# A change to a kernel

A Trainium2 kernel in Tile. Each change is traced through the code before it is run; then its result is given, and at the end why.

## The inputs

From the reference program:

~~~python
D_MODEL = 1024
BATCH = 1
SEQ = 512
DEPTH = 1
ROPE_THETA = 10000.0
NORM_EPS = 1e-6
GN_EPS = 1e-5
RET_HEADS = 4
RET_DK = 64
RET_DV = 128
RET_CHUNK = 128
NSA_HEADS = 8
NSA_KV_HEADS = 2
NSA_DK = 64
NSA_GROUP = NSA_HEADS // NSA_KV_HEADS
CMP_BLOCK = 32
CMP_STRIDE = 16
CMP_HID = 256
SLC_BLOCK = 64
SLC_TOPK = 16
SLC_LOCAL = 2
WINDOW = 512
NSA_QBLOCK = 128
SEL_BIG = 1e9
NEG = -1e30
D_RET = RET_HEADS * RET_DV
D_NSA = NSA_HEADS * NSA_DK
D_MIX = D_RET + D_NSA
RET_QK = RET_HEADS * RET_DK
NSA_KV = NSA_KV_HEADS * NSA_DK
NSA_GATES = 3 * NSA_HEADS
SPLITS = [RET_QK, RET_QK, D_RET, D_RET, D_NSA] + [NSA_KV] * 6 + [NSA_GATES]
IN_COLS = sum(SPLITS)
D_FF = 2816
CONV_WIDTH = 3
kernel_name = 'hybrid_retention_nsa_convffn_sandwich'
_drawn_inputs = setup_inputs
def setup_inputs(seed: int = 0) -> dict:
    key = jax.random.key(seed)
    ks = jax.random.split(key, 20)
    L = DEPTH
    def nrm(k, shape, scale):
        return jax.random.normal(k, shape, jnp.float32) * scale
    def gain(k, shape):
        return 1.0 + 0.02 * jax.random.normal(k, shape, jnp.float32)
    return {
        'x': nrm(ks[0], (BATCH, SEQ, D_MODEL), 1.0),
        'norm_mix_pre': gain(ks[1], (L, D_MODEL)),
        'w_in': nrm(ks[2], (L, D_MODEL, IN_COLS), D_MODEL ** -0.5),
        'ret_gn_w': gain(ks[3], (L, D_RET)),
        'cmp_k_pos': nrm(ks[4], (L, CMP_BLOCK, NSA_DK), 0.02),
        'cmp_k_w1': nrm(ks[5], (L, CMP_BLOCK * NSA_DK, CMP_HID), (CMP_BLOCK * NSA_DK) ** -0.5),
        'cmp_k_w2': nrm(ks[6], (L, CMP_HID, NSA_DK), CMP_HID ** -0.5),
        'cmp_v_pos': nrm(ks[7], (L, CMP_BLOCK, NSA_DK), 0.02),
        'cmp_v_w1': nrm(ks[8], (L, CMP_BLOCK * NSA_DK, CMP_HID), (CMP_BLOCK * NSA_DK) ** -0.5),
        'cmp_v_w2': nrm(ks[9], (L, CMP_HID, NSA_DK), CMP_HID ** -0.5),
        'w_out': nrm(ks[10], (L, D_MIX, D_MODEL), D_MIX ** -0.5),
        'norm_mix_post': gain(ks[11], (L, D_MODEL)),
        'norm_ffn_pre': gain(ks[12], (L, D_MODEL)),
        'ffn_w_up': nrm(ks[13], (L, D_MODEL, 2 * D_FF), D_MODEL ** -0.5),
        'ffn_conv': nrm(ks[14], (L, CONV_WIDTH, 2 * D_FF), CONV_WIDTH ** -0.5),
        'ffn_w_down': nrm(ks[15], (L, D_FF, D_MODEL), D_FF ** -0.5),
        'norm_ffn_post': gain(ks[16], (L, D_MODEL)),
    }
def setup_inputs(seed=0):
    import zlib
    import numpy as np
    out = dict(_drawn_inputs(seed))
    spreads = {}
    factors = {'ret_gn_w': 3.929,
     'cmp_k_pos': 64.0,
     'cmp_v_pos': 6.579,
     'norm_mix_post': 3.439,
     'norm_ffn_pre': 3.483,
     'norm_ffn_post': 17.482}
    for name, (base, spread) in spreads.items():
        noise = np.random.default_rng([zlib.crc32(name.encode()), seed]).standard_normal(out[name].shape)
        drawn = base * np.exp(spread * noise) if base else spread * noise
        out[name] = __import__('jax').numpy.asarray(drawn.astype(out[name].dtype))
    for name, factor in factors.items():
        out[name] = (out[name] * factor).astype(out[name].dtype)
    return out
~~~

## The kernel

This version passes the check below.

~~~python
from contextlib import ExitStack
import numpy as np
import concourse.bacc as bacc
import concourse.bass as bass
import concourse.tile as tile
from concourse import mybir
F32 = mybir.dt.float32
F32R = mybir.dt.float32r
AF = mybir.ActivationFunctionType
ALU = mybir.AluOpType
AX = mybir.AxisListType
P = 128
D = 1024
S = 512
NT = 4
KT = 8
DFF = 2816
NF = DFF // P
NCMP = 31
NEG = -1e30
RH = 4
GELU_C = 0.7978845608028654
ORDER = (0, 1, 2, 3)
FILL = (14, 15, 16)
SCALE = "AD"
def _rope_tables(pos, dim):
    inv = 1.0 / (10000.0 ** (np.arange(0, dim, 2, dtype=np.float32) / np.float32(dim)))
    ang = pos.astype(np.float32)[:, None] * inv.astype(np.float32)[None, :]
    c, s = np.cos(ang).astype(np.float32), np.sin(ang).astype(np.float32)
    return np.concatenate([c, c], 1), np.concatenate([-s, s], 1)
class _Pack:
    def __init__(self):
        self.parts, self.off, self.n = [], {}, 0
    def add(self, name, a):
        a = np.ascontiguousarray(a, dtype=np.float32).reshape(P, -1)
        self.off[name] = (self.n, a.shape[1])
        self.parts.append(a)
        self.n += a.shape[1]
    def array(self):
        return np.ascontiguousarray(np.concatenate(self.parts, 1))
def _constants():
    pk = _Pack()
    pk.add("ident", np.eye(P))
    c, s = _rope_tables(np.arange(S), 64)
    pk.add("C", c.reshape(NT, P, 64).transpose(1, 0, 2))
    pk.add("S", s.reshape(NT, P, 64).transpose(1, 0, 2))
    i = np.arange(P)
    tri = np.zeros((P, S))
    tri[:, S - P:] = np.where(i[None, :] <= i[:, None], 0.0, NEG)
    pk.add("mask", tri)
    pk.add("rmask", np.where(i[:, None] <= i[None, :], 1.0, 0.0))
    end = np.arange(32) * 16 + 31
    tok = np.arange(S).reshape(NT, P).T
    ok = end[None, None, :] <= tok[:, :, None]
    pk.add("cadd", np.where(ok, 0.0, NEG))
    pk.add("cmul", np.where(ok, 1.0, 0.0))
    gam = 1.0 - 2.0 ** (-5.0 - np.arange(RH, dtype=np.float64))
    pk.add("ks", gam[None, :] ** (-(i[:, None] + 1.0)) / 8.0)
    xi = gam[None, :] ** (i[:, None] + 1.0)
    pk.add("xi", xi)
    pk.add("xi2", xi * xi)
    pk.add("gC", np.stack([np.repeat(gam[2 * p:2 * p + 2] ** 128.0, 64) for p in range(2)], 1))
    cc, cs = _rope_tables(np.tile(end, 4), 64)
    pk.add("Cc", cc)
    pk.add("Sc", cs)
    return pk
def _layout(inp):
    f = lambda n: np.asarray(inp[n])
    x = f("x")[0]
    d = {"x": np.ascontiguousarray(x)}
    d["xT"] = np.ascontiguousarray(x.T.reshape(4, 2, P, S).transpose(0, 2, 1, 3))
    w = f("w_in")[0]
    o = np.cumsum([0, 256, 256, 512, 512, 512, 128, 128, 128, 128, 128, 128, 24])
    rq, rk, rv, rg, nq, kcm, vcm, ksl, vsl, kwn, vwn, ng = [w[:, o[i]:o[i + 1]] for i in range(12)]
    def kpack(m, n):
        k, c = m.shape
        return np.ascontiguousarray(m.reshape(k // (P * n), n, P, c).transpose(0, 2, 1, 3))
    for name, cols in (("w_rg", [rg]), ("w_k", [ksl, kwn, kcm, vcm]), ("w_v", [vsl, vwn, ng]),
                       ("w_nq", [nq]), ("w_rqk", [rq, rk]), ("w_rv", [rv])):
        d[name] = kpack(np.concatenate(cols, 1), 2)
    for kv in "kv":
        m = f(f"cmp_{kv}_w1")[0].reshape(2, 16, 64, 256).transpose(0, 2, 1, 3).reshape(P, 16, 256)
        d[f"w1{kv}"] = np.ascontiguousarray(m.reshape(P, 4, 4, 256).transpose(1, 0, 2, 3))
    wo = f("w_out")[0]
    ret = wo[:512]
    nsa = wo[512:].reshape(2, 2, 2, 64, D).transpose(0, 2, 1, 3, 4).reshape(512, D)
    wo = np.concatenate([ret, nsa], 0)
    d["wo0"] = kpack(wo[:, :512], 2)
    d["wo1"] = kpack(wo[:, 512:], 2)
    up = f("ffn_w_up")[0].reshape(KT, P, 2, NF, P)
    d["wup"] = np.ascontiguousarray(up.transpose(3, 2, 1, 0, 4))
    d["wdn"] = np.ascontiguousarray(f("ffn_w_down")[0].reshape(NF, P, 1, D))
    d["bcast"] = np.stack([f("norm_mix_post")[0], f("norm_ffn_pre")[0], f("norm_ffn_post")[0]], 0)
    d["gnw"] = np.ascontiguousarray(f("ret_gn_w"))
    d["nw"] = np.ascontiguousarray(f("norm_mix_pre")[0].reshape(KT, P).T)
    sm = _Pack()
    pos = np.stack([f(f"cmp_{kv}_pos")[0].reshape(2, 16, 64).transpose(0, 2, 1).reshape(P, 16) for kv in "kv"], 1)
    sm.add("pos", pos)
    sm.add("cw", f("ffn_conv")[0].reshape(3, 2 * NF, P).transpose(2, 1, 0))
    for kv in "kv":
        sm.add(f"w2{kv}", f(f"cmp_{kv}_w2")[0].reshape(2, P, 64).transpose(1, 0, 2))
    d["small"] = sm.array()
    cn = _constants()
    d["consts"] = cn.array()
    return d, sm.off, cn.off
PE, ACT, DVE, POOL, SP = "tensor", "scalar", "vector", "gpsimd", "sync"
WAIT = {PE: (0, 197, 197, 197, 100), ACT: (275, 34, 142, 195, 100), DVE: (210, 150, 127, 160, 100),
        POOL: (205, 61, 60, 95, 100), SP: (160, 160, 160, 160, 0)}
WAIT = {a: dict(zip((PE, ACT, DVE, POOL, SP), w)) for a, w in WAIT.items()}
OUTS = ("out", "accum_out", "ap")
class _Op:
    __slots__ = ("idx", "alts", "rank", "deps", "nwait", "users", "news", "tiles", "start", "end", "eng", "ready", "gelu")
class _Plan:
    def __init__(self, nc):
        self.nc, self.ops, self.slots, self.hist, self.order_of = nc, [], {}, {}, {}
        self.rank = 0
    def engine(self, *names):
        plan = self
        class proxy:
            def __getattr__(self, method):
                return lambda *a, **k: plan.record(names, method, a, k)
        return proxy()
    def tile(self, pool, shape, dt, name, tag, bufs):
        t = pool.tile(shape, dt, name=name, tag=tag, bufs=bufs)
        self.slots[t.tensor.name] = (tag, bufs)
        return t
    @staticmethod
    def region(ap):
        row = ap.ap[0][0]
        p0, f0 = divmod(ap.offset, row) if row else (0, ap.offset)
        parts = ((1 << ap.ap[0][1]) - 1) << p0
        if bass.MemoryType.PSUM in str(ap.space):
            return 1, 1
        offs = np.array([f0])
        for st, n in ap.ap[1:]:
            if st:
                offs = (offs[:, None] + st * np.arange(n)[None, :]).reshape(-1)
        bits = np.zeros(int(offs.max()) + 1, np.uint8)
        bits[offs] = 1
        return parts, int.from_bytes(np.packbits(bits, bitorder="little").tobytes(), "little")
    def record(self, names, method, a, k):
        return self.add({n: (method, a, k) for n in names})
    def add(self, alts):
        op = _Op()
        method, a, k = next(iter(alts.values()))
        op.idx, op.rank = len(self.ops), (self.rank, len(self.ops))
        op.alts = {n: (*x, self.cost(n, *x)) for n, x in alts.items()}
        op.gelu = next((x for x in list(a) + list(k.values()) if x in (AF.Gelu_apprx_tanh, AF.Exp, AF.Tanh)), None)
        op.deps, op.users, op.news, op.tiles = {}, [], [], set()
        acc = [(x, i == 0 or n in OUTS) for i, (n, x) in enumerate([(str(i), x) for i, x in enumerate(a)] + list(k.items()))
               if isinstance(x, bass.AP)]
        for ap, w in acc:
            name = ap.tensor.name
            if name not in self.slots:
                continue
            op.tiles.add(name)
            if name not in self.hist:
                self.hist[name] = []
                op.news.append(name)
                self.order_of[name] = len(self.order_of)
            pm, fm = self.region(ap)
            keep = []
            for e in self.hist[name]:
                j, w2, pm2, fm2 = e
                hit = pm & pm2 and fm & fm2
                if hit and (w or w2) and j != op.idx:
                    op.deps[j] = op.deps.get(j, False) or (w2 and not w)
                if not (w and hit and not (pm2 & ~pm) and not (fm2 & ~fm)):
                    keep.append(e)
            keep.append((op.idx, w, pm, fm))
            self.hist[name] = keep
        self.ops.append(op)
        return op
    @staticmethod
    def cost(eng, method, a, k):
        size = lambda ap: int(np.prod([n for _, n in ap.ap[1:]]))
        aps = [x for x in list(a) + list(k.values()) if isinstance(x, bass.AP)]
        n = max(size(x) for x in aps[:2]) if len(aps) > 1 else size(aps[0])
        psum = any(bass.MemoryType.PSUM in str(x.space) for x in aps)
        ptr = [x for x in aps[1:] if size(x) == 1]
        if method == "dma_start":
            return 475.0
        if method == "memset":
            return 60 + n / 2.0
        if eng == PE:
            if method == "transpose":
                return 110.0
            m, n = size(a[1]), size(a[2])
            if a[1].dtype == F32:
                return max(4 * n / 2.4, 2 * m / 1.2) + 4
            return max(n / 2.4 + 3, m / 1.2)
        if eng == ACT:
            return (52 if psum else 93) + 0.834 * n + 93 * len(ptr)
        if eng == DVE:
            if method == "reciprocal":
                return 60 + 8.4 * n
            if method in ("tensor_scalar", "tensor_copy") and not psum:
                return 62 + n / 1.92 + 65 * len(ptr)
            return 69 + n / 0.96 + (60 * len(ptr) if method == "scalar_tensor_tensor" else 0)
        if k.get("op") == ALU.pow:
            return 400 + 140.0 * n
        return 70 + (2.25 if method == "tensor_tensor" else 3.5) * n
    def schedule(self):
        ops = self.ops
        users = {}
        for op in ops:
            for t in op.tiles:
                users[t] = users.get(t, 0) + 1
        queue, free = {}, {}
        for op in ops:
            op.nwait = len(op.deps)
            op.ready = 560.0
            for j in op.deps:
                ops[j].users.append(op)
            for t in op.news:
                tag, bufs = self.slots[t]
                queue.setdefault(tag, []).append(t)
                free.setdefault(tag, [(0.0, SP)] * bufs)
        live = set()
        head = {tag: 0 for tag in queue}
        tend = {}
        clock = {PE: 0.0, ACT: 0.0, DVE: 0.0, POOL: 0.0, SP: 0.0}
        avail = {e: [] for e in clock}
        table, dma = None, 0.0
        order = []
        def release(op):
            for e in op.alts:
                avail[e].append(op)
        for op in ops:
            if not op.nwait:
                release(op)
        def slot(op, e):
            at = 0.0
            seen = {}
            for t in sorted(op.tiles - live, key=self.order_of.get):
                tag = self.slots[t][0]
                i = seen.get(tag, 0)
                q = queue[tag]
                if head[tag] + i >= len(q) or q[head[tag] + i] != t or i >= len(free[tag]):
                    return None
                f, by = free[tag][i]
                at = max(at, f + WAIT[by][e] if f else 0.0)
                seen[tag] = i + 1
            return at
        while len(order) < len(ops):
            best = None
            for e, now in clock.items():
                pick = None
                for op in avail[e]:
                    at = op.ready
                    if not op.tiles <= live:
                        s = slot(op, e)
                        if s is None:
                            continue
                        at = max(at, s)
                    at = max(at, now)
                    key = (at if at > now else now, op.rank)
                    if pick is None or key < pick[0]:
                        pick = (key, op, at)
                if pick and (best is None or pick[2] < best[2]):
                    best = (e, pick[1], pick[2])
            if best is None:
                raise RuntimeError("no operation can go next")
            e, op, at = best
            method, a, k, cost = op.alts[e]
            if e == ACT and op.gelu is not None:
                kind = op.gelu == AF.Gelu_apprx_tanh
                if table is not None and table != kind:
                    cost += 1283
                table = kind
            op.eng, op.start, op.end = e, at, at + cost
            clock[e] = op.end
            if method == "dma_start":
                nbytes = a[0].size() * 4 if callable(a[0].size) else a[0].size * 4
                dma = max(dma, op.end) + nbytes / 350.0
                op.end = dma + 2000
            for x in op.alts:
                avail[x].remove(op)
            for t in op.tiles - live:
                tag = self.slots[t][0]
                free[tag].pop(0)
                head[tag] += 1
            live |= op.tiles
            for t in op.tiles:
                users[t] -= 1
                tend[t] = max(tend.get(t, (0.0, SP)), (op.end, e))
                if not users[t]:
                    tag = self.slots[t][0]
                    free[tag].append(tend[t])
                    free[tag].sort()
            for u in op.users:
                for x in u.alts:
                    u.ready = max(u.ready, op.end + WAIT[e][x])
                u.nwait -= 1
                if not u.nwait:
                    release(u)
            order.append(op)
        self.order = order
        return order
    def emit(self, tc):
        _Plan.last = self
        with tc.manual_schedule():
            for op in self.schedule():
                method, a, k, _ = op.alts[op.eng]
                i = getattr(getattr(self.nc, op.eng), method)(*a, **k)
                op.ready = i.ins.name
def _body(ctx, tc, io, out, soff, coff):
    nc = tc.nc
    cp = ctx.enter_context(tc.tile_pool(name="cp", bufs=1))
    st = ctx.enter_context(tc.tile_pool(name="st", bufs=4))
    gp = ctx.enter_context(tc.tile_pool(name="gp", bufs=1))
    pp = ctx.enter_context(tc.tile_pool(name="pp", bufs=1, space=bass.MemoryType.PSUM))
    plan = _Plan(nc)
    pe, act, dve, pool, sync = (plan.engine(e) for e in (PE, ACT, DVE, POOL, SP))
    dve_pool = plan.engine(DVE, POOL)
    cnt = [0]
    def nm(s):
        cnt[0] += 1
        return f"{s}_{cnt[0]}"
    def s4(shape, dt=F32, n="s"):
        return plan.tile(gp, shape, dt, nm(n), "s4", 18)
    def k8(shape, dt=F32, n="k"):
        return plan.tile(gp, shape, dt, nm(n), "k8", 5)
    def s2(shape, dt=F32, n="t"):
        return plan.tile(gp, shape, dt, nm(n), "s2", 6)
    def f2(shape, dt=F32, n="t"):
        return plan.tile(gp, shape, dt, nm(n), "f2", 6)
    def pt(shape, dt=F32, n="P"):
        return plan.tile(gp, shape, dt, nm(n), "P", 8)
    def small(shape, dt=F32, n="ce"):
        return plan.tile(gp, shape, dt, nm(n), "ce", 4)
    def tiny(shape, n="y"):
        return plan.tile(gp, shape, F32, nm(n), "tiny", 16)
    def keep(shape, dt=F32, n="c"):
        n = nm(n)
        return plan.tile(cp, shape, dt, n, n, 1)
    def acc(n="acc"):
        return plan.tile(pp, [P, 512], F32, nm(n), "acc", 4)
    def mps(n="m"):
        return plan.tile(pp, [P, 512], F32, nm(n), "m", 3)
    def pvps(n="pv"):
        return plan.tile(pp, [P, 512], F32, nm(n), "pv", 1)
    def copy(o, i, scale=None, engs="A"):
        k = {} if scale is None else {"scale": scale}
        alts = {}
        if "A" in engs:
            alts[ACT] = ("activation", (o, i, AF.Copy), k)
        for c, e in (("D", DVE), ("P", POOL)):
            if c in engs and scale is None:
                alts[e] = ("tensor_copy", (o, i), {})
            elif c in engs:
                alts[e] = ("tensor_scalar", (o, i, scale, None), {"op0": ALU.mult})
        plan.add(alts)
    def f(ap):
        return ap.bitcast(F32)
    taken = [0]
    def nextw(src, a, b, eng=dve, wide=False):
        raw = plan.tile(st, [P, a, b], F32, nm("raw"), "raw", 2)
        first = taken[0] == 0
        parts = [slice(q, q + 1) for q in range(a)] if first else [slice(0, a)]
        taken[0] += 1
        for q in parts:
            (act if first and q.start == 0 else sync).dma_start(raw[:, q], src[:, q])
        if wide:
            both = k8([P, 2, a, b], F32R, "wb")
            wh, wl = both[:, 0], both[:, 1]
        else:
            wh = plan.tile(st, [P, a, b], F32R, nm("wh"), "wh", 3)
            wl = plan.tile(st, [P, a, b], F32R, nm("wl"), "wl", 3)
        for q in parts:
            copy(wh[:, q], raw[:, q], engs="AD" if first else "A")
            eng.tensor_tensor(wl[:, q], raw[:, q], f(wh[:, q]), op=ALU.subtract)
        return wh, wl
    sm = keep([P, io["small"].shape[1]], F32, "sm")
    xh, xl = [], []
    nw = keep([P, KT], F32, "nw")
    mhalf = keep([P, 8], F32, "mhalf")
    pool.memset(mhalf, -0.5)
    act.activation(tiny([P, 8], "warm"), mhalf, AF.Exp)
    warm = keep([P, 512], mybir.dt.bfloat16, "warm")
    dve.memset(warm, 0.0)
    wps = pvps("warm")
    for _ in range(10):
        pe.matmul(wps, warm[:, 0:P], warm, start=True, stop=True)
    cn = keep([P, io["consts"].shape[1]], F32, "cn")
    def load_x(j):
        raw = s4([P, 2, S], n="xraw")
        for a in range(2):
            sync.dma_start(raw[:, a, :], io["xT"][j, :, a, :])
            if j == 0 and a == 0:
                sync.dma_start(nw, io["nw"])
        h, l = s4([P, 2, S], F32R, "xh"), s4([P, 2, S], F32R, "xl")
        for a in range(2):
            sc = nw[:, 2 * j + a:2 * j + a + 1]
            copy(h[:, a, :], raw[:, a, :], scale=sc)
            dve.scalar_tensor_tensor(l[:, a, :], raw[:, a, :], sc, f(h[:, a, :]), op0=ALU.mult, op1=ALU.subtract)
        xh.append(h)
        xl.append(l)
    def C(name):
        o, n = coff[name]
        return cn[:, o:o + n]
    def M(name):
        o, n = soff[name]
        return sm[:, o:o + n]
    ident = C("ident")
    ropeC = C("C").rearrange("p (t d) -> p t d", t=NT)
    ropeS = C("S").rearrange("p (t d) -> p t d", t=NT)
    gnw = keep([P, 512], F32, "gnw")
    def rsqrt(o, var, n):
        pool.tensor_tensor(o, var, mhalf[:, :n], op=ALU.pow)
    ss = keep([P, 4], F32, "ss")
    rstd = keep([P, 4], F32, "rstd")
    nrstd = keep([P, 4], F32, "nrstd")
    hrstd = keep([P, 4], F32, "hrstd")
    ksr = keep([P, 4, RH], F32, "ksr")
    def input_squares():
        for t in range(NT):
            raw = s4([P, D], n="xnat")
            sync.dma_start(raw, io["x"][t * P:(t + 1) * P, :])
            act.activation(raw, raw, AF.Square, accum_out=ss[:, t:t + 1])
    def input_norm():
        sync.dma_start(cn, io["consts"])
        sync.dma_start(sm, io["small"])
        sync.dma_start(gnw, io["gnw"].to_broadcast([P, 512]))
        dve.tensor_scalar(ss, ss, 1.0 / D, 1e-6, op0=ALU.mult, op1=ALU.add)
        rsqrt(rstd, ss, 4)
        dve.tensor_scalar(nrstd, rstd, -1.0, None, op0=ALU.mult)
        dve.tensor_scalar(hrstd, rstd, 0.5, None, op0=ALU.mult)
        dve.tensor_tensor(ksr, rstd.unsqueeze(2).to_broadcast([P, 4, RH]),
                          C("ks").unsqueeze(1).to_broadcast([P, 4, RH]), op=ALU.mult)
    def mm3(o, ah, al, bh, bl, start, stop):
        pe.matmul(o, ah, bh, start=start, stop=False)
        pe.matmul(o, ah, bl, start=False, stop=False)
        pe.matmul(o, al, bh, start=False, stop=stop)
    class Chunk:
        def __init__(self, src, lh, ll, ncols, evac):
            self.src, self.lh, self.ll, self.n, self.evac = src, lh, ll, ncols, evac
            self.acc = [acc() for _ in range(NT)]
        def part(self, js, each=None, wide=False):
            W = {j: nextw(self.src[j], 2, self.n, wide=wide) for j in js}
            if 3 in js:
                order = [(j, a, t) for t in range(NT) for j in js for a in range(2)]
            else:
                order = [(j, a, t) for j in js for a in range(2) for t in range(NT)]
            for j, a, t in order:
                wh, wl = W[j]
                ts = slice(t * P, (t + 1) * P)
                mm3(self.acc[t][:, :self.n], self.lh[j][:, a, ts], self.ll[j][:, a, ts], wh[:, a, :], wl[:, a, :],
                    j == 0 and a == 0, j == 3 and a == 1)
                if j == 3 and a == 1:
                    self.evac(t, self.acc[t])
        def run(self):
            for j in range(4):
                self.part([j])
    def rope(o, xr, nh, t, outdup=False, split=None, eng=dve):
        temp = f2
        ct = ropeC[:, t, :].unsqueeze(1)
        st_ = ropeS[:, t, :].unsqueeze(1)
        a = f2([P, nh, 64], n="ra")
        b = f2([P, nh, 64], n="rb")
        eng.tensor_tensor(a, xr, ct.to_broadcast([P, nh, 64]), op=ALU.mult)
        eng.tensor_tensor(b[:, :, 0:32], xr[:, :, 32:64], st_[:, :, 0:32].to_broadcast([P, nh, 32]), op=ALU.mult)
        eng.tensor_tensor(b[:, :, 32:64], xr[:, :, 0:32], st_[:, :, 32:64].to_broadcast([P, nh, 32]), op=ALU.mult)
        if outdup:
            eng.tensor_tensor(o, a.unsqueeze(2).to_broadcast([P, nh, 2, 64]),
                              b.unsqueeze(2).to_broadcast([P, nh, 2, 64]), op=ALU.add)
        elif split:
            for i, o in enumerate(split):
                eng.tensor_tensor(o.rearrange("p (h d) -> p h d", h=4), a[:, 4 * i:4 * i + 4, :],
                                  b[:, 4 * i:4 * i + 4, :], op=ALU.add)
        else:
            eng.tensor_tensor(o, a, b, op=ALU.add)
    def transpose4(bank, src):
        m = bank("tp").rearrange("p (a b) -> p a b", a=4)
        for q in range(4):
            pe.transpose(m[:, q, :], src(q), ident)
        return m
    G = []
    def ev_rg(t, a):
        g = G[0][:, t, :]
        th = f2([P, 512], n="th")
        act.activation(th, a, AF.Tanh, scale=hrstd[:, t:t + 1])
        copy(g, a, scale=hrstd[:, t:t + 1])
        dve.scalar_tensor_tensor(g, th, 1.0, g, op0=ALU.add, op1=ALU.mult)
        dve_pool.tensor_tensor(g, g, gnw, op=ALU.mult)
    KH, KL = k8([P, 4, S], F32R, "KH"), k8([P, 4, S], F32R, "KL")
    TC = [k8([P, 16, 2, 2, 32], F32R, "Tc") for _ in range(2)]
    for kv in range(2):
        pool.memset(f(TC[kv][64:128, :, :, :, 31:32]), 0.0)
    pos = M("pos").rearrange("p (a j) -> p a j", a=2)
    kbuf, qbuf = [None] * NT, [None] * NT
    def ev_k(t, a):
        xr = pt([P, 4, 64], n="xr")
        copy(xr, a[:, 0:256].rearrange("p (h d) -> p h d", h=4), scale=rstd[:, t:t + 1])
        kcd = pt([P, 4, 2, 64], n="kcd")
        copy(kcd, a[:, 256:512].rearrange("p (h d) -> p h d", h=4).unsqueeze(2).to_broadcast([P, 4, 2, 64]),
             scale=rstd[:, t:t + 1])
        kbuf[t] = xr, kcd
    def post_k(t):
        ts = slice(t * P, (t + 1) * P)
        xr, kcd = kbuf[t]
        kd = f2([P, 4, 2, 64], n="kd")
        rope(kd, xr, 4, t, outdup=True)
        m = transpose4(mps, lambda q: kd[:, q, :, :].rearrange("p a d -> p (a d)"))
        copy(KH[:, :, ts], m)
        dve.tensor_tensor(KL[:, :, ts], m, f(KH[:, :, ts]), op=ALU.subtract)
        m = transpose4(mps, lambda q: kcd[:, q, :, :].rearrange("p a d -> p (a d)"))
        U = f2([P, 4, 8, 16], n="U")
        mv = m.rearrange("p (kv g) (n j) -> p kv (g n) j", kv=2, j=16)
        Uv = U.rearrange("p (kv g) n j -> p kv (g n) j", kv=2)
        for kv in range(2):
            dve.tensor_tensor(Uv[:, kv], mv[:, kv], pos[:, kv, :].unsqueeze(1).to_broadcast([P, 16, 16]), op=ALU.add)
        for kv in range(2):
            for half in range(2):
                n0, u0 = 8 * t - half, 0
                if n0 < 0:
                    n0, u0 = 0, 1
                n1 = 8 * t + 8 - half
                r = slice(64 * half, 64 * half + 64)
                src = U[r, 2 * kv:2 * kv + 2, u0:8, :]
                hi = TC[kv][r, :, 0, :, n0:n1].rearrange("p j g n -> p g n j")
                lo = TC[kv][r, :, 1, :, n0:n1].rearrange("p j g n -> p g n j")
                copy(hi, src)
                dve.tensor_tensor(lo, src, f(hi), op=ALU.subtract)
    VV = [s4([P, 2, 4, 2, 64], F32R, "VV") for _ in range(2)]
    igates = keep([P, NT, 3, 8], F32, "igates")
    def ev_v(t, a):
        av = a[:, 0:256].rearrange("p (h d) -> p h d", h=4)
        v = VV[t // 2][:, t % 2]
        copy(v[:, :, 0, :], av, scale=rstd[:, t:t + 1])
        dve.scalar_tensor_tensor(v[:, :, 1, :], av, rstd[:, t:t + 1], f(v[:, :, 0, :]), op0=ALU.mult, op1=ALU.subtract)
        g = igates[:, t].rearrange("p a b -> p (a b)")
        act.activation(g, a[:, 256:280], AF.Exp, scale=nrstd[:, t:t + 1])
        dve.tensor_scalar(g, g, 1.0, None, op0=ALU.add)
    TQ = [s4([P, 4, 2, P], F32R, "TQ") for _ in range(NT)]
    def ev_nq(t, a):
        xr = pt([P, 8, 64], n="xr")
        copy(xr, a.rearrange("p (h d) -> p h d", h=8), scale=rstd[:, t:t + 1])
        qbuf[t] = xr
    def post_nq(t):
        qn = f2([P, 8, 64], n="qn")
        rope(qn, qbuf[t], 8, t)
        m = transpose4(mps, lambda q: qn[:, 2 * q:2 * q + 2, :].rearrange("p a d -> p (a d)"))
        for e in range(2):
            r = slice(64 * e, 64 * e + 64)
            z = slice(64 - 64 * e, 128 - 64 * e)
            copy(TQ[t][r, :, e, :], m[r])
            dve.tensor_tensor(TQ[t][z, :, e, :], m[r], f(TQ[t][r, :, e, :]), op=ALU.subtract)
    KC = keep([P, 2, 64], F32R, "KC")
    VC = keep([P, 2, 4, 2, 64], F32R, "VC")
    pool.memset(f(VC), 0.0)
    cbank = []
    def compress_mm(kv, j4):
        if len(cbank) <= kv:
            cbank.append((mps if kv else pvps)("cacc"))
        a = cbank[kv][:, 0:256]
        wh, wl = nextw(io["w1v" if kv else "w1k"][j4], 4, 256, eng=dve_pool)
        for jj in range(4):
            j = 4 * j4 + jj
            lhs = TC[kv][:, j].rearrange("p a g n -> p (a g n)")
            pe.matmul(a, lhs, wh[:, jj, :], start=j == 0, stop=False)
            pe.matmul(a, lhs, wl[:, jj, :], start=False, stop=j == 15)
    def compress():
        tmp = f2([64, 512], n="ctmp")
        hid = f2([64, 512], n="hid")
        u = f2([64, 512], n="cu")
        for kv in range(2):
            c = slice(256 * kv, 256 * kv + 256)
            copy(tmp[:, c], cbank[kv][64:128, 0:256])
            dve.tensor_tensor(hid[:, c], cbank[kv][0:64, 0:256], tmp[:, c], op=ALU.add)
        dve.tensor_tensor(u, hid, hid, op=ALU.mult)
        dve.tensor_scalar(u, u, 0.044715, 1.0, op0=ALU.mult, op1=ALU.add)
        dve.tensor_tensor(u, u, hid, op=ALU.mult)
        act.activation(u, u, AF.Tanh, scale=GELU_C)
        dve.scalar_tensor_tensor(hid, u, 1.0, hid, op0=ALU.add, op1=ALU.mult)
        m = mps("hT")
        for q in range(4):
            pe.transpose(m[:, q * 64:q * 64 + 64], hid[:, q * P:(q + 1) * P], ident[:64, :64])
        hk = f2([P, 2, 64], n="hidT")
        dve.tensor_scalar(hk.rearrange("p a n -> p (a n)"), m[:, 0:128], 0.5, None, op0=ALU.mult)
        hv = f2([P, 2, 2, 4, 32], n="hidT")
        for hc in range(2):
            src = m[:, 128 + hc * 64:192 + hc * 64].rearrange("p (g n) -> p g n", g=2)
            dve.tensor_scalar(hv[:, hc], src.unsqueeze(2).to_broadcast([P, 2, 4, 32]), 0.5, None, op0=ALU.mult)
        w2k, w2v = (M(n).rearrange("p (a d) -> p a d", a=2) for n in ("w2k", "w2v"))
        o = mps("kvc")
        for hc in range(2):
            pe.matmul(o[0:64, 0:64], hk[:, hc, :], w2k[:, hc, :], start=hc == 0, stop=hc == 1)
        for g in range(2):
            for hc in range(2):
                pe.matmul(o[:, 64 + g * 64:128 + g * 64], hv[:, hc, g].rearrange("p a n -> p (a n)"), w2v[:, hc, :],
                          start=hc == 0, stop=hc == 1)
        ra, rb = small([64, 64], n="ra"), small([64, 64], n="rb")
        cc, cs = C("Cc"), C("Sc")
        dve.tensor_tensor(ra, o[0:64, 0:64], cc[0:64], op=ALU.mult)
        dve.tensor_tensor(rb[:, 0:32], o[0:64, 32:64], cs[0:64, 0:32], op=ALU.mult)
        dve.tensor_tensor(rb[:, 32:64], o[0:64, 0:32], cs[0:64, 32:64], op=ALU.mult)
        kd = small([64, 2, 64], n="kcdup")
        dve.tensor_tensor(kd, ra.unsqueeze(1).to_broadcast([64, 2, 64]),
                          rb.unsqueeze(1).to_broadcast([64, 2, 64]), op=ALU.add)
        ov = o[:, 64:192].rearrange("p (g d) -> p g d", g=2)
        for h in range(4):
            r = slice(32 * h, 32 * h + 32)
            copy(VC[r, :, h, 0, :], ov[r])
            dve.tensor_tensor(VC[r, :, h, 1, :], ov[r], f(VC[r, :, h, 0, :]), op=ALU.subtract)
        m2 = mps("kcT")
        pe.transpose(m2[:, 0:64], kd.rearrange("p a d -> p (a d)"), ident[:64, :64])
        copy(KC[:, 0, :], m2[:, 0:64])
        dve.tensor_tensor(KC[:, 1, :], m2[:, 0:64], f(KC[:, 0, :]), op=ALU.subtract)
    y32 = [s4([P, 2, S], n="y32") for _ in range(2)]
    cadd = C("cadd").rearrange("p (t n) -> p t n", t=NT)
    cmul = C("cmul").rearrange("p (t n) -> p t n", t=NT)
    mask = C("mask")
    class Unit:
        def __init__(self, g, qb):
            self.g, self.qb, self.N = g, qb, P * (qb + 1)
            self.qts = [TQ[qb][:, 2 * g + h // 2, h % 2, :] for h in range(4)]
            self.sums, self.rr, self.nmx = tiny([P, 12], "sums"), tiny([P, 12], "rr"), tiny([P, 8], "nmx")
            self.gt = igates[:, qb, :, 4 * g:4 * g + 4]
            self.Ps, self.pv = [None, None], None
        def gate(self, b):
            s = slice(4 * b, 4 * b + 4)
            r = self.rr[:, s]
            dve.scalar_tensor_tensor(r, self.sums[:, s], 1e-30, self.gt[:, b, :], op0=ALU.max, op1=ALU.mult)
            dve.reciprocal(r, r)
        def soft(self, b):
            N, Ps = self.N, []
            self.Ps[b] = Ps
            n = 512 // N if N <= 256 else 1
            def score(h0):
                m = mps("s")[:, :n * N].rearrange("p (h k) -> p h k", h=n)
                pg = pt([P, n, N], n="P")
                for i in range(n):
                    pe.matmul(m[:, i, :], self.qts[h0 + i], KH[:, 2 * b + self.g, :N], start=True, stop=False)
                    pe.matmul(m[:, i, :], self.qts[h0 + i], KL[:, 2 * b + self.g, :N], start=False, stop=True)
                for i in range(n):
                    c = 4 * b + h0 + i
                    dve.tensor_tensor_reduce(pg[:, i, :], m[:, i, :], mask[:, S - N:], scale=-0.125, scalar=3e38,
                                             op0=ALU.add, op1=ALU.min, accum_out=self.nmx[:, c:c + 1])
                    act.activation(pg[:, i, :], pg[:, i, :], AF.Exp, bias=self.nmx[:, c:c + 1], scale=-1.0,
                                   accum_out=self.sums[:, 4 + c:5 + c])
                    Ps.append(pg[:, i, :])
                if h0 + n == 4:
                    self.gate(b + 1)
                    for i in range(4):
                        sc = self.rr[:, 4 * (b + 1) + i:4 * (b + 1) + i + 1]
                        copy(Ps[i], Ps[i], scale=sc, engs=SCALE)
            for h in range(0, 4, n):
                score(h)
        def out(self, b):
            if self.pv is None:
                self.pv = pvps()
            Ps, parts = self.Ps[b], {}
            def trans(kb):
                m = transpose4(mps, lambda h: Ps[h][:, kb * P:(kb + 1) * P])
                ph, pl = s2([P, 4, P], F32R, "ph"), s2([P, 4, P], F32R, "pl")
                copy(ph, m)
                dve.tensor_tensor(pl, m, f(ph), op=ALU.subtract)
                parts[kb] = ph, pl
            def pvmm(kb):
                ph, pl = parts[kb]
                v = VV[kb // 2][:, kb % 2, 2 * b + self.g].rearrange("p a d -> p (a d)")
                last = b == 1 and kb == self.qb
                pe.matmul(self.pv, v, ph.rearrange("p a b -> p (a b)"), start=b == 0 and kb == 0, stop=False)
                pe.matmul(self.pv, v, pl.rearrange("p a b -> p (a b)"), start=False, stop=last)
            for kb in range(self.qb + 1):
                trans(kb)
                if kb > 0:
                    pvmm(kb - 1)
            pvmm(self.qb)
        def csoft(self):
            g, qb = self.g, self.qb
            m = mps("cs").rearrange("p (h n) -> p h n", n=32)
            for h in range(4):
                pe.matmul(m[:, h, :], self.qts[h], KC[:, 0, 32 * g:32 * g + 32], start=True, stop=False)
                pe.matmul(m[:, h, :], self.qts[h], KC[:, 1, 32 * g:32 * g + 32], start=False, stop=True)
            e = small([P, 4, 32])
            mx = tiny([P, 4], "cmx")
            dve.tensor_tensor(e, m[:, 0:4, :], cadd[:, qb, :].unsqueeze(1).to_broadcast([P, 4, 32]), op=ALU.add)
            dve.tensor_reduce(mx, e, axis=AX.X, op=ALU.max)
            dve.tensor_tensor(e, e, mx.unsqueeze(2).to_broadcast([P, 4, 32]), op=ALU.subtract)
            act.activation(e, e, AF.Exp, scale=0.125)
            dve.tensor_tensor(e, e, cmul[:, qb, :].unsqueeze(1).to_broadcast([P, 4, 32]), op=ALU.mult)
            dve.tensor_reduce(self.sums[:, 0:4], e, axis=AX.X, op=ALU.add)
            self.gate(0)
            dve.tensor_tensor(e, e, self.rr[:, 0:4].unsqueeze(2).to_broadcast([P, 4, 32]), op=ALU.mult)
            self.e = e
        def cout(self):
            m = mps("ct")
            pe.transpose(m[:, 0:P], self.e.rearrange("p h n -> p (h n)"), ident)
            ch, cl = small([P, P], F32R, "ch"), small([P, P], F32R, "cl")
            copy(ch, m[:, 0:P])
            dve.tensor_tensor(cl, m[:, 0:P], f(ch), op=ALU.subtract)
            for h in range(4):
                vc = VC[:, self.g, h].rearrange("p a d -> p (a d)")
                for c in (ch, cl):
                    pe.matmul(self.pv[:, h * P:(h + 1) * P], vc, c, start=False, stop=False)
        def finish(self):
            g, ts = self.g, slice(self.qb * P, self.qb * P + P)
            lo = s2([64, 512], n="pvl")
            copy(lo, self.pv[64:128, :])
            for q in range(2):
                dve.tensor_tensor(y32[g][64 * q:64 * q + 64, :, ts],
                                  self.pv[0:64, 256 * q:256 * q + 256].rearrange("p (a b) -> p a b", a=2),
                                  lo[:, 256 * q:256 * q + 256].rearrange("p (a b) -> p a b", a=2), op=ALU.add)
    RN, RQ, RK, RV, rets, yns, rdefer = [], [], [], [], [], [], []
    def ret_alloc():
        RQ.append(s4([P, NT, 2, P], n="RQ"))
        RK.append(k8([P, NT, 2, 2, P], n="RK"))
        pool.memset(RK[0][0:64, :, :, 1, :], 0.0)
        pool.memset(RK[0][64:128, :, :, 0, :], 0.0)
        RV.append(k8([P, NT, 512], n="RV"))
        RN.append(s4([P, NT, 256], n="RN"))
        G.append(k8([P, NT, 512], n="G"))
    def ev_rqk(t, a):
        xr = f2([P, 8, 64], n="xr")
        copy(xr[:, 0:4, :], a[:, 0:256].rearrange("p (h d) -> p h d", h=4), scale=rstd[:, t:t + 1])
        dve.tensor_tensor(xr[:, 4:8, :], a[:, 256:512].rearrange("p (h d) -> p h d", h=4),
                          ksr[:, t, :].unsqueeze(2).to_broadcast([P, 4, 64]), op=ALU.mult)
        kn, qn = RN[0][:, t, :], f2([P, 256], n="rqn")
        rope(xr, xr, 8, t, split=(qn, kn), eng=dve_pool)
        def later():
            m = transpose4(acc, lambda q: (qn, kn)[q // 2][:, (q % 2) * P:(q % 2 + 1) * P])
            copy(RQ[0][:, t], m[:, 0:2, :])
            for q in range(2):
                r = slice(64 * q, 64 * q + 64)
                copy(RK[0][r, t, :, q, :], m[r, 2:4, :])
        rdefer.append(later)
    def ev_rv(t, a):
        copy(RV[0][:, t, :], a, scale=rstd[:, t:t + 1])
    yh, yl = [], []
    def y_alloc():
        for _ in range(4):
            yh.append(s4([P, 2, S], F32R, "yh"))
            yl.append(s4([P, 2, S], F32R, "yl"))
    ST = keep([P, 2, 2, P], F32, "ST")
    pool.memset(ST, 0.0)
    gC = C("gC")
    def ret_a(t):
        rq, rk, rv = RQ[0][:, t], RK[0][:, t], RV[0][:, t, :]
        m = acc("rs").rearrange("p (h i) -> p h i", h=4)
        for h in range(4):
            pe.matmul(m[:, h, :], rk[:, h // 2, h % 2, :], rq[:, h // 2, :], start=True, stop=True)
        sT = f2([P, 4, P], n="sT")
        dve.tensor_tensor(sT, m, C("rmask").unsqueeze(1).to_broadcast([P, 4, P]), op=ALU.mult)
        o = acc("ro").rearrange("p (h e) -> p h e", h=4)
        for h in range(4):
            pe.matmul(o[:, h, :], sT[:, h, :], rv[:, h * P:(h + 1) * P], start=True, stop=t == 0)
            if t > 0:
                pe.matmul(o[:, h, :], rq[:, h // 2, :], ST[:, h // 2, h % 2, :], start=False, stop=True)
        if t < 3:
            kvp = acc("kv").rearrange("p (a b e) -> p a b e", a=2, b=2)
            for p in range(2):
                pe.matmul(kvp[:, p].rearrange("p b e -> p (b e)"), RN[0][:, t, p * P:(p + 1) * P],
                          rv[:, 256 * p:256 * p + 256], start=True, stop=True)
            for q in range(2):
                r = slice(64 * q, 64 * q + 64)
                if t > 0:
                    dve.tensor_tensor(ST[r, :, q, :], kvp[r, :, q, :], ST[r, :, q, :], op=ALU.add)
                else:
                    dve.tensor_copy(ST[r, :, q, :], kvp[r, :, q, :])
            for p in range(2):
                dve.tensor_scalar(ST[:, p], ST[:, p], gC[:, p:p + 1], None, op0=ALU.mult)
        bs, mv = tiny([P, 4, 6], "bs"), tiny([P, 4, 2], "mv")
        for h in range(4):
            dve.bn_stats(bs[:, h, :], o[:, h, :])
            dve.bn_aggr(mv[:, h, :], bs[:, h, :])
        rs = tiny([P, 4], "rs")
        dve.tensor_tensor(rs, mv[:, :, 1], C("xi2"), op=ALU.mult)
        dve.tensor_scalar(rs, rs, 1e-5, None, op0=ALU.add)
        rsqrt(rs, rs, 4)
        pool.tensor_tensor(rs, rs, C("xi"), op=ALU.mult)
        gv = G[0][:, t, :].rearrange("p (h e) -> p h e", h=4)
        dve_pool.tensor_tensor(gv, gv, rs.unsqueeze(2).to_broadcast([P, 4, P]), op=ALU.mult)
        rets.append((o, mv, gv))
    def ret_n(t):
        o, mv, gv = rets[t]
        yn = f2([P, 4, P], n="yn")
        yns.append(yn)
        for h in range(4):
            dve.scalar_tensor_tensor(yn[:, h, :], o[:, h, :], mv[:, h, 0:1], gv[:, h, :], op0=ALU.subtract,
                                     op1=ALU.mult)
    def ret_b(t):
        ts = slice(t * P, (t + 1) * P)
        m = transpose4(acc, lambda q: yns[t][:, q, :])
        for p in range(2):
            copy(yh[p][:, :, ts], m[:, 2 * p:2 * p + 2, :])
            dve.tensor_tensor(yl[p][:, :, ts], m[:, 2 * p:2 * p + 2, :], f(yh[p][:, :, ts]), op=ALU.subtract)
    def y_nsa(g, qb):
        ts = slice(qb * P, qb * P + P)
        copy(yh[2 + g][:, :, ts], y32[g][:, :, ts])
        dve.tensor_tensor(yl[2 + g][:, :, ts], y32[g][:, :, ts], f(yh[2 + g][:, :, ts]), op=ALU.subtract)
    mix = []
    sm2 = keep([P, NT, 2], F32, "sm2")
    junk = keep([P, 512], mybir.dt.bfloat16, "junk")
    def ev_wo0(t, a):
        mix.append(s4([P, D], n="mix"))
        dve.tensor_tensor(mix[t][:, 0:512], a, wpost[:, 0:512], op=ALU.mult)
        act.activation(junk, a, AF.Square, accum_out=sm2[:, t, 0:1])
    ck = Chunk(io["w_k"], xh, xl, 512, ev_k)
    for j in range(4):
        if j == 3:
            input_squares()
        load_x(j)
        if j == 3:
            input_norm()
        ck.part([j])
    cq = Chunk(io["w_nq"], xh, xl, 512, ev_nq)
    for t in range(NT):
        cq.part([t])
        post_k(t)
    cv = Chunk(io["w_v"], xh, xl, 280, ev_v)
    for t in range(NT):
        cv.part([t])
        post_nq(t)
    ret_alloc()
    cr = Chunk(io["w_rqk"], xh, xl, 512, ev_rqk)
    for t in range(NT):
        cr.part([t])
        compress_mm(0, t)
        compress_mm(1, t)
    compress()
    units = [Unit(g, qb) for qb in ORDER for g in range(2)]
    steps = [(u, b) for u in units for b in range(2)]
    for i, ((u, b), (w, c)) in enumerate(zip(steps + [(None, 0)], [(None, 0)] + steps)):
        plan.rank = 10 + i / 2
        if u:
            u.soft(b)
            if b == 1:
                u.csoft()
        if w:
            w.out(c)
            if c == 0:
                w.cout()
            else:
                w.finish()
    plan.rank = FILL[0]
    Chunk(io["w_rv"], xh, xl, 512, ev_rv).run()
    plan.rank = FILL[1]
    for op in rdefer:
        op()
    Chunk(io["w_rg"], xh, xl, 512, ev_rg).run()
    plan.rank = FILL[2]
    y_alloc()
    for t in range(NT + 1):
        if t < NT:
            ret_a(t)
        if t > 0:
            ret_n(t - 1)
            ret_b(t - 1)
    plan.rank = 20
    wpost = s4([P, D], n="wpost")
    sync.dma_start(wpost, io["bcast"][0:1, :].to_broadcast([P, D]))
    c0 = Chunk(io["wo0"], yh, yl, 512, ev_wo0)
    c0.part([0])
    c0.part([1])
    plan.rank = 18
    for u in units:
        y_nsa(u.g, u.qb)
    plan.rank = 30
    c0.part([2, 3])
    wpre = s4([P, D], n="wpre")
    sync.dma_start(wpre, io["bcast"][1:2, :].to_broadcast([P, D]))
    w1p = [nextw(io["wo1"][j], 2, 512, wide=j == 3) for j in range(4)]
    h2h = [k8([P, 4, S], F32R, "h2h") for _ in range(2)]
    h2l = [k8([P, 4, S], F32R, "h2l") for _ in range(2)]
    x2 = []
    hns = [None] * NT
    def wo1(t):
        ts = slice(t * P, (t + 1) * P)
        a = acc("wo1")
        for j in range(4):
            for b in range(2):
                mm3(a, yh[j][:, b, ts], yl[j][:, b, ts], w1p[j][0][:, b, :], w1p[j][1][:, b, :],
                    j == 0 and b == 0, j == 3 and b == 1)
        act.activation(junk, a, AF.Square, accum_out=sm2[:, t, 1:2])
        r = tiny([P, 6], "r1")
        dve.tensor_tensor(r[:, 0:1], sm2[:, t, 0:1], sm2[:, t, 1:2], op=ALU.add)
        dve.tensor_scalar(r[:, 0:1], r[:, 0:1], 1.0 / D, 1e-6, op0=ALU.mult, op1=ALU.add)
        rsqrt(r[:, 1:2], r[:, 0:1], 1)
        xr = s4([P, D], n="xres")
        sync.dma_start(xr, io["x"][ts, :])
        x2.append(mix[t])
        dve.tensor_tensor(mix[t][:, 512:1024], a, wpost[:, 512:1024], op=ALU.mult)
        for c in range(2):
            cs = slice(512 * c, 512 * c + 512)
            dve.scalar_tensor_tensor(mix[t][:, cs], mix[t][:, cs], r[:, 1:2], xr[:, cs], op0=ALU.mult, op1=ALU.add)
            act.activation(xr[:, cs], mix[t][:, cs], AF.Square, accum_out=r[:, 4 + c:5 + c])
        dve.tensor_tensor(r[:, 2:3], r[:, 4:5], r[:, 5:6], op=ALU.add)
        dve.tensor_scalar(r[:, 2:3], r[:, 2:3], 1.0 / D, 1e-6, op0=ALU.mult, op1=ALU.add)
        rsqrt(r[:, 3:4], r[:, 2:3], 1)
        for c in range(2):
            cs = slice(512 * c, 512 * c + 512)
            dve.scalar_tensor_tensor(xr[:, cs], mix[t][:, cs], r[:, 3:4], wpre[:, cs], op0=ALU.mult, op1=ALU.mult)
        hns[t] = xr
    def h2(t):
        ts = slice(t * P, (t + 1) * P)
        for q in range(2):
            m = transpose4(mps, lambda k: hns[t][:, (4 * q + k) * P:(4 * q + k + 1) * P])
            copy(h2h[q][:, :, ts], m)
            dve.tensor_tensor(h2l[q][:, :, ts], m, f(h2h[q][:, :, ts]), op=ALU.subtract)
    cw = M("cw").rearrange("p (c w) -> p c w", w=3)
    acts = [s4([P, 2, S], n="act") for _ in range(NF // 2)]
    def up(a, w, c0, c1):
        wh, wl = w
        for k in range(KT):
            bh, bl = h2h[k // 4][:, k % 4, c0:c1], h2l[k // 4][:, k % 4, c0:c1]
            pe.matmul(a[:, c0:c1], wh[:, k, :], bh, start=k == 0, stop=False)
            pe.matmul(a[:, c0:c1], wh[:, k, :], bl, start=False, stop=False)
            pe.matmul(a[:, c0:c1], wl[:, k, :], bh, start=False, stop=k == KT - 1)
    def conv(a, i):
        v = pt([P, S], n="v")
        copy(v, a, scale=cw[:, i, 2:3])
        dve.scalar_tensor_tensor(v[:, 1:], a[:, :S - 1], cw[:, i, 1:2], v[:, 1:], op0=ALU.mult, op1=ALU.add)
        dve.scalar_tensor_tensor(v[:, 2:], a[:, :S - 2], cw[:, i, 0:1], v[:, 2:], op0=ALU.mult, op1=ALU.add)
        return v
    def glu(i, ag, av):
        g = conv(ag, i)
        act.activation(g, g, AF.Gelu_apprx_tanh)
        v = conv(av, NF + i)
        dve.tensor_tensor(acts[i // 2][:, i % 2, :], g, v, op=ALU.mult)
    for t in range(NT):
        wo1(t)
        h2(t)
    ws = [nextw(io["wup"][i // 2, i % 2], KT, P, wide=i == 3) for i in range(4)]
    ab = [acc("up") for _ in range(4)]
    for c0 in (0, 256):
        for i in range(4):
            up(ab[i], ws[i], c0, c0 + 256)
    glu(0, ab[0], ab[1])
    glu(1, ab[2], ab[3])
    for i in range(2, NF):
        ag, av = acc("ug"), acc("uv")
        up(ag, nextw(io["wup"][i, 0], KT, P), 0, S)
        up(av, nextw(io["wup"][i, 1], KT, P), 0, S)
        glu(i, ag, av)
    wfin = s4([P, D], n="wfin")
    sync.dma_start(wfin, io["bcast"][2:3, :].to_broadcast([P, D]))
    dacc = [[acc("d"), acc("d")] for t in range(2)]
    dacc += [[mps("d"), mps("d")], [mps("d"), pvps("d")]]
    TAIL = 4
    def split_act(k):
        src = acts[k // 2][:, k % 2, :]
        ah, al = pt([P, S], F32R, "ah"), pt([P, S], F32R, "al")
        copy(ah, src)
        dve.tensor_tensor(al, src, f(ah), op=ALU.subtract)
        return ah, al
    def down(t, k, A, W):
        ts = slice(t * P, (t + 1) * P)
        (ah, al), (wh, wl) = A, W
        for c in range(2):
            cs = slice(c * 512, c * 512 + 512)
            mm3(dacc[t][c], ah[:, ts], al[:, ts], wh[:, 0, cs], wl[:, 0, cs], k == 0, k == NF - 1)
    for k in range(NF - TAIL):
        W = nextw(io["wdn"][k], 1, D)
        A = split_act(k)
        for t in range(NT):
            down(t, k, A, W)
    tail = []
    for k in range(NF - TAIL, NF):
        tail.append((split_act(k), nextw(io["wdn"][k], 1, D, wide=k >= NF - 1)))
    for t in range(NT):
        ts = slice(t * P, (t + 1) * P)
        for c in range(2):
            cs = slice(c * 512, c * 512 + 512)
            for q in range(TAIL):
                (ah, al), (wh, wl) = tail[q]
                mm3(dacc[t][c], ah[:, ts], al[:, ts], wh[:, 0, cs], wl[:, 0, cs], False, q == TAIL - 1)
        s = tiny([P, 4], "fs")
        os = [f2([P, 512], n="o") for c in range(2)]
        for c in range(2):
            act.activation(junk, dacc[t][c], AF.Square, scale=D ** -0.5, accum_out=s[:, c:c + 1])
            dve.tensor_tensor(os[c], dacc[t][c], wfin[:, c * 512:c * 512 + 512], op=ALU.mult)
        dve.scalar_tensor_tensor(s[:, 2:3], s[:, 0:1], 1e-6, s[:, 1:2], op0=ALU.add, op1=ALU.add)
        rsqrt(s[:, 3:4], s[:, 2:3], 1)
        for c in range(2):
            cs = slice(c * 512, c * 512 + 512)
            dve.scalar_tensor_tensor(os[c], os[c], s[:, 3:4], x2[t][:, cs], op0=ALU.mult, op1=ALU.add)
            sync.dma_start(out[ts, cs], os[c])
    plan.emit(tc)
def kernel(**inputs):
    from concourse.bass_utils import run_bass_kernel_spmd
    arrays, soff, coff = _layout(inputs)
    nc = bacc.Bacc("TRN2", target_bir_lowering=False, num_devices=1)
    io = {k: nc.dram_tensor(k, v.shape, F32, kind="ExternalInput").ap() for k, v in arrays.items()}
    out = nc.dram_tensor("out_0_dram", (S, D), F32, kind="ExternalOutput").ap()
    with tile.TileContext(nc) as tc, ExitStack() as ctx:
        _body(ctx, tc, io, out, soff, coff)
    r = run_bass_kernel_spmd(nc, [arrays], core_ids=[0])
    return r.results[0]["out_0_dram"].reshape(1, S, D)
~~~

## The check

Each version is built for the chip and then run in the instruction-level simulator with its race detector on. The run must end, and the outputs must be finite and agree with the reference within bounds. A version can fail by a data race, a semaphore race, a deadlock, NaN or inf, wrong values, a read of memory that it has not written, or a refusal by the build. The simulator fills memory that was never written with NaN and refuses most reads of bytes that still belong to an earlier tile. Tile gives a tile its slot at its first write; tiles of one tag take their slots in the order in which the code first writes them, while other ready work may be reordered; a deadlock over slots is found when the kernel is built.

## Change 1, to the kernel above

~~~diff
--- before.py
+++ after.py
@@ -383,12 +383,15 @@
     for _ in range(10):
         pe.matmul(wps, warm[:, 0:P], warm, start=True, stop=True)
     cn = keep([P, io["consts"].shape[1]], F32, "cn")
+    xraw, xnat = [], []
     def load_x(j):
-        raw = s4([P, 2, S], n="xraw")
+        xraw.append(s4([P, 2, S], n="xraw"))
         for a in range(2):
-            sync.dma_start(raw[:, a, :], io["xT"][j, :, a, :])
+            sync.dma_start(xraw[j][:, a, :], io["xT"][j, :, a, :])
             if j == 0 and a == 0:
                 sync.dma_start(nw, io["nw"])
+    def split_x(j):
+        raw = xraw[j]
         h, l = s4([P, 2, S], F32R, "xh"), s4([P, 2, S], F32R, "xl")
         for a in range(2):
             sc = nw[:, 2 * j + a:2 * j + a + 1]
@@ -415,13 +418,11 @@
     ksr = keep([P, 4, RH], F32, "ksr")
     def input_squares():
         for t in range(NT):
-            raw = s4([P, D], n="xnat")
-            sync.dma_start(raw, io["x"][t * P:(t + 1) * P, :])
+            raw = xnat[t]
             act.activation(raw, raw, AF.Square, accum_out=ss[:, t:t + 1])
     def input_norm():
         sync.dma_start(cn, io["consts"])
         sync.dma_start(sm, io["small"])
-        sync.dma_start(gnw, io["gnw"].to_broadcast([P, 512]))
         dve.tensor_scalar(ss, ss, 1.0 / D, 1e-6, op0=ALU.mult, op1=ALU.add)
         rsqrt(rstd, ss, 4)
         dve.tensor_scalar(nrstd, rstd, -1.0, None, op0=ALU.mult)
@@ -436,8 +437,8 @@
         def __init__(self, src, lh, ll, ncols, evac):
             self.src, self.lh, self.ll, self.n, self.evac = src, lh, ll, ncols, evac
             self.acc = [acc() for _ in range(NT)]
-        def part(self, js, each=None, wide=False):
-            W = {j: nextw(self.src[j], 2, self.n, wide=wide) for j in js}
+        def part(self, js, pre=None):
+            W = {j: pre or nextw(self.src[j], 2, self.n) for j in js}
             if 3 in js:
                 order = [(j, a, t) for t in range(NT) for j in js for a in range(2)]
             else:
@@ -705,6 +706,7 @@
                                   lo[:, 256 * q:256 * q + 256].rearrange("p (a b) -> p a b", a=2), op=ALU.add)
     RN, RQ, RK, RV, rets, yns, rdefer = [], [], [], [], [], [], []
     def ret_alloc():
+        sync.dma_start(gnw, io["gnw"].to_broadcast([P, 512]))
         RQ.append(s4([P, NT, 2, P], n="RQ"))
         RK.append(k8([P, NT, 2, 2, P], n="RK"))
         pool.memset(RK[0][0:64, :, :, 1, :], 0.0)
@@ -798,13 +800,21 @@
         dve.tensor_tensor(mix[t][:, 0:512], a, wpost[:, 0:512], op=ALU.mult)
         act.activation(junk, a, AF.Square, accum_out=sm2[:, t, 0:1])
     ck = Chunk(io["w_k"], xh, xl, 512, ev_k)
+    load_x(0)
+    w01 = [nextw(io["w_k"][0], 2, 512)]
+    load_x(1)
+    w01.append(nextw(io["w_k"][1], 2, 512))
+    load_x(2)
+    load_x(3)
+    for t in range(NT):
+        xnat.append(s4([P, D], n="xnat"))
+        sync.dma_start(xnat[t], io["x"][t * P:(t + 1) * P, :])
     for j in range(4):
+        split_x(j)
         if j == 3:
             input_squares()
-        load_x(j)
-        if j == 3:
             input_norm()
-        ck.part([j])
+        ck.part([j], pre=w01[j] if j < 2 else None)
     cq = Chunk(io["w_nq"], xh, xl, 512, ev_nq)
     for t in range(NT):
         cq.part([t])
~~~

### Trace

1. The hunks, in order.
 - `xraw, xnat = [], []` is added. `load_x` keeps only the DMAs into `s4` tiles and into `nw`; `split_x(j)` takes the `xh`/`xl` writes.
 - `input_squares` loses its tile and its DMA, and reads `xnat[t]`. `input_norm` loses the `gnw` DMA.
 - `Chunk.part` drops `each` and `wide`, gains `pre`, and uses `pre or nextw(...)`.
 - `ret_alloc` gains the `gnw` DMA.
 - The driver hoists four `load_x` calls, two `nextw` calls (tags `raw`, `wh`, `wl`) and four `xnat` DMAs. The loop then splits, squares, normalises and multiplies.

2. Names and signatures. Besides `ck.part([j], pre=w01[j] if j < 2 else None)`, `part` is called as `self.part([j])`, `cq.part([t])`, `cv.part([t])`, `cr.part([t])`, `c0.part([0])`, `c0.part([1])` and `c0.part([2, 3])`. None passes `wide` or `each`; the remaining `wide=` uses go straight to `nextw`, whose signature is unchanged. `pre` is the tuple `(wh, wl)`. A two-element tuple is true without its members being tested, so `pre or` never asks an access pattern for a truth value. For `c0.part([2, 3])`, `pre` is None and each j gets its own `nextw`.

3. Who writes `xraw[j]` before `split_x(j)` reads it? `load_x(0)` to `load_x(3)` run in order and append before indexing, so `xraw[j]` is tile j. Each call issues two DMAs, a=0 and a=1, which cover both 512-column halves. `split_x` reads `raw[:, a, :]`; `add` finds the overlapping earlier write in `self.hist[name]` and adds the dependency. `nw` is still loaded under `if j == 0 and a == 0` inside `load_x(0)`, recorded well before `sc = nw[:, ...]`. `xh.append(h)` happens in `split_x(j)`, ahead of `ck.part([j])`, and `ck` holds the same list objects, so `self.lh[j]` exists at j = 0, 1, 2 and 3.

4. Slots of tag `s4`, 18 in all. Formerly the order was xraw0, xh0, xl0, and so on. The recorded order of first writes is now xraw0..3 (4), xnat0..3 (8), then xh0, xl0 up to xh3, xl3 (16). All sixteen fit with nothing freed. Could xh0 wait for ever, standing behind xnat3 in the queue? `slot` returns None for xh0 until `head[tag]` reaches it, which needs the xraw and xnat DMAs to have been scheduled, though not finished. Those DMAs sit on `sync`, read only DRAM inputs, have no dependencies and find free slots. Nothing they need comes from xh0.

5. Next on the same tag: TQ0, TQ1 and TQ2 are first written in `post_nq(0..2)`, then VV0 and VV1 in `ev_v` at j == 3, then TQ3. The first two take slots 17 and 18. TQ2 onward needs a slot back. Each xraw is released after its two `copy` and two `scalar_tensor_tensor` reads; each xnat after its `Square`. All of those are recorded and runnable before `cq` ends, and none waits on TQ or VV. By the old order the same sixteen tiles had been taken by this point, so the later live sets (y32, RQ, RN, yh) are unaltered.

6. Tags `raw` (2), `wh` (3) and `wl` (3). `w01[0]` takes raw0, wh0, wl0; `w01[1]` takes raw1, wh1, wl1. At j = 2, `nextw` wants a third `raw`: raw0 is freed once its copies and subtracts are done, and these depend only on its own DMAs. wh2 and wl2 take the third slots. At j = 3, wh3 needs wh0 back, hence the sixteen (a, t) groups of `mm3` for j = 0; these need xh0, xl0 and four `acc` banks, all available. The order of first writes is still 0, 1, 2, 3, so the queue order of these tags is the old one. `taken[0] == 0` still holds for `w01[0]` alone, so the split loads, one on `act` and one on `sync`, stay with w_k[0].

7. The squares. `act.activation(raw, raw, AF.Square, accum_out=ss[:, t:t + 1])` reads `xnat[t]`, whole [P, 1024] tiles filled by one DMA each over rows t*128 to t*128+127. Four columns of `ss` are written before `input_norm` reads `ss`. `split_x(3)` now precedes the squares, but neither touches the other's tiles. `input_norm` still precedes `ck.part([3])`, whose `ev_k` reads `rstd`; `cn` and `sm` are loaded there too, ahead of `ropeC`, `pos` and `ks` reads in record order.

8. Is `gnw` read before its moved DMA? Its only reader is `dve_pool.tensor_tensor(g, g, gnw, op=ALU.mult)` in `ev_rg`, recorded by the `w_rg` chunk. `ret_alloc()` is called before `cr`, and the `w_rg` chunk comes after `FILL[1]`. The write is in the history first, so the read depends on it. The tile has its own tag with one slot.

9. Completion order of the hoisted DMAs. The Trainium skill says that DMA completion is not FIFO per issuing engine, so issuing fifteen loads early orders nothing by itself. Each load here fills disjoint bytes, and each consumer carries its own dependency: `xraw[j]`, `raw`, `nw` and `xnat[t]` each have a direct writer, and the semaphores come from those accesses. No consumer relies on a sibling DMA landing.

10. PSUM, space and values. `ck.acc` keeps four banks; `j == 0 and a == 0` still starts each, and matmuls to one bank stay in record order since `region` returns the same bits for any PSUM access. Tile shapes and buffer counts are unchanged, so no pool grows. Every operand is of a kind used before: DMAs into SBUF, ACT and DVE reads of SBUF. The arithmetic on each element is the same.

11. The emitted order. `schedule` appends an operation only once its dependencies are done and its slot is on the free list, so every wait points to an earlier operation in that order. A stop would need a slot cycle, and steps 4 to 6 found none.

12. Weighing. No fault was found. The riskiest new access is xh0's first write, now queued behind all xnat tiles on `s4`; the 18 slots in `"s4", 18` against 16 tiles close it. The moved `gnw` load is closed by `ret_alloc()` standing before the `w_rg` chunk. The forecast is a pass.

Verdict before the run: it passes the check (chance of passing: 93 in 100).

### Result

The version passed the check.

## Why change 1 passed

A near version read memory that it had not written, or went out of bounds:

~~~text
RuntimeError: Attempt to read data for sbuf tensor rstd_10_76 (id: 14) accessed memory that's uninitialized
~~~

From that version to this one:

~~~diff
--- before.py
+++ after.py
@@ -812,9 +812,8 @@
     for j in range(4):
         split_x(j)
+        if j == 3:
+            input_squares()
+            input_norm()
         ck.part([j], pre=w01[j] if j < 2 else None)
-        if j == 2:
-            input_squares()
-        elif j == 3:
-            input_norm()
     cq = Chunk(io["w_nq"], xh, xl, 512, ev_nq)
     for t in range(NT):
~~~

The easiest place to break is the order of `input_norm()` and `ck.part([3])`. `ck.part([3])` calls `self.evac(t, self.acc[t])`, which is `ev_k`, and that copies with `scale=rstd[:, t:t + 1]`. `rstd` is written only by `rsqrt(rstd, ss, 4)` in `input_norm`.

The rule comes from the code: `add` adds a dependency only on accesses already in `self.hist[name]`. A read recorded before any write depends on no writer, and the later write then waits for that read.

Here `if j == 3:` runs `input_squares()` and `input_norm()` before `ck.part([j], ...)`, so each `ev_k` copy depends on the write.

The near version called `input_norm()` under `elif j == 3:` after `ck.part`. Its run stopped on "rstd_10_76" as "uninitialized". The message names the tensor but not the reader; `ev_k` at j = 3 is its first reader in record order. The kernel before the change was protected by the same order.

The other moves hold too. `xraw` and `xnat` are loaded before `split_x` and the squares, the sixteen input tiles fit the 18 `s4` slots, and the `gnw` load in `ret_alloc()` precedes `ev_rg`.

On a chip. No chip run of this version is shown, and a pass in the simulator leaves that open.

The trace in hindsight. The forecast was right. Step 7 decided it: "`input_norm` still precedes `ck.part([3])`, whose `ev_k` reads `rstd`"; step 12 did not rank that as the riskiest place, though the near version failed exactly there.

Step 6 is false in "the sixteen (a, t) groups of `mm3` for j = 0": two values of a and four of t give 8 groups, 24 matmuls. Step 9 is false in "fifteen loads": four `load_x` calls give 9 DMAs, the two `nextw` calls 3, `xnat` 4, so 16, of which 15 are on `sync` and one on `act`. Neither count changes the verdict.

The pass settles the open doubt over slots of `s4`, `raw`, `wh` and `wl` for the build. No step rested on left-out lines.

To carry over. When loads and statistics are hoisted or regrouped around a loop whose last trip runs an evacuation callback, check that every tensor the callback reads is written in an earlier recorded call, because this planner orders a read only after writes recorded before it.
